# A change to a kernel

A Trainium2 kernel in raw Bass. Each change is traced through the code before it is run; then its result is given, and at the end why.

## The inputs

From the reference program:

~~~python
D_MODEL = 1024
BATCH = 1
SEQ = 1024
DEPTH = 1
MIX_WIDTH = D_MODEL
SGU_WIDTH = MIX_WIDTH // 2
SGU_GROUPS = 8
SGU_GROUP_DIM = SGU_WIDTH // SGU_GROUPS
CHUNK = 128
DIFF_WIDTH = MIX_WIDTH - SGU_WIDTH
DIFF_HEADS = 4
DIFF_HEAD_DIM = DIFF_WIDTH // (2 * DIFF_HEADS)
DIFF_V_DIM = 2 * DIFF_HEAD_DIM
Q_BLOCK = 128
REL_BUCKETS = 32
REL_MAX_DIST = 128
PEER_HEADS = 8
PEER_N_KEYS = 128
PEER_EXPERTS = PEER_N_KEYS * PEER_N_KEYS
PEER_TOPK = 16
PEER_KEY_DIM = 256
PEER_HALF = PEER_KEY_DIM // 2
PEER_TOKEN_BLOCK = 128
IN_COLS = 2 * SGU_WIDTH + 3 * DIFF_WIDTH
N_ADA = 6
EPS = 1e-6
kernel_name = "hybrid_sgu_diffattn_peer_block"
_drawn_inputs = setup_inputs
def setup_inputs(seed: int = 0) -> dict:
    key = jax.random.key(seed)
    ks = jax.random.split(key, 20)
    f32 = jnp.float32
    D = D_MODEL
    nrm = lambda k, shape, s: jax.random.normal(k, shape, f32) * s
    return {
        "x": nrm(ks[0], (BATCH, SEQ, D), 1.0),
        "c": nrm(ks[1], (BATCH, D), 1.0),
        "w_ada": nrm(ks[2], (DEPTH, D, N_ADA * D), 0.5 * D ** -0.5),
        "b_ada": nrm(ks[3], (DEPTH, N_ADA * D), 0.01),
        "norm_g": 1.0 + nrm(ks[4], (DEPTH, 4, D), 0.05),
        "w_in": nrm(ks[5], (DEPTH, D, IN_COLS), D ** -0.5),
        "sgu_ln_g": 1.0 + nrm(ks[6], (DEPTH, SGU_WIDTH), 0.05),
        "sgu_ln_b": nrm(ks[7], (DEPTH, SGU_WIDTH), 0.01),
        "sgu_w": nrm(ks[8], (DEPTH, SGU_GROUPS, CHUNK, CHUNK), CHUNK ** -0.5),
        "sgu_b": 1.0 + nrm(ks[9], (DEPTH, SGU_GROUPS, CHUNK), 0.1),
        "diff_lambda": nrm(ks[10], (DEPTH, 4, DIFF_HEAD_DIM), 0.1),
        "diff_subln_g": 1.0 + nrm(ks[11], (DEPTH, DIFF_V_DIM), 0.05),
        "rel_bias": nrm(ks[12], (REL_BUCKETS, DIFF_HEADS), 0.5),
        "w_out": nrm(ks[13], (DEPTH, MIX_WIDTH, D), MIX_WIDTH ** -0.5),
        "peer_w_query": nrm(ks[14], (DEPTH, D, PEER_HEADS * PEER_KEY_DIM), D ** -0.5),
        "peer_sub_keys": nrm(ks[15], (DEPTH, PEER_HEADS, 2, PEER_N_KEYS, PEER_HALF), PEER_HALF ** -0.5),
        "peer_u": nrm(ks[16], (DEPTH, PEER_EXPERTS, D), D ** -0.5),
        "peer_v": nrm(ks[17], (DEPTH, PEER_EXPERTS, D), D ** -0.5),
    }
def setup_inputs(seed=0):
    import zlib
    import numpy as np
    out = dict(_drawn_inputs(seed))
    spreads = {}
    factors = {'sgu_ln_b': 5.417}
    for name, (base, spread) in spreads.items():
        noise = np.random.default_rng([zlib.crc32(name.encode()), seed]).standard_normal(out[name].shape)
        drawn = base * np.exp(spread * noise) if base else spread * noise
        out[name] = __import__('jax').numpy.asarray(drawn.astype(out[name].dtype))
    for name, factor in factors.items():
        out[name] = (out[name] * factor).astype(out[name].dtype)
    return out
~~~

## The kernel

This version passes the check below. Parts that the changes do not touch are left out, as marked.

~~~python
import math
import concourse.bass as bass
from concourse import mybir
from contextlib import ExitStack
import numpy as np
F32 = mybir.dt.float32
F32R = mybir.dt.float32r
U32 = mybir.dt.uint32
I32 = mybir.dt.int32
ALU = mybir.AluOpType
ACT = mybir.ActivationFunctionType
AX = mybir.AxisListType
P = 128
D = 1024
DC = D // P
S = 1024
TT = S // P
HALF = 512
HEADS = 8
TOPK = 16
NKEY = 128
HC = 2 * HEADS
ETILES = NKEY
NQ = HC
LOWEST = -3.0e38
GT = 8
GBLK = 32
EPS = 1e-6
NG = 3
ND = TT - NG
T0 = NG * P
TD = ND * P
# ... lines 33 to 41 stand in the diff
    def __init__(self, nc, ctx, h_rows, u_rows, v_rows):
        sb = lambda n, s, d=F32: ctx.enter_context(nc.sbuf_tensor(n, s, d, side="right"))
# ... lines 44 to 50 stand in the diff
        self.index_ready = [sem(f"row_index_ready{i}") for i in range(NG)]
        self.fetched = [sem(f"fetched{i}") for i in range(NBUF)]
        self.consumed, self.gelu_done, self.coef_done = sem("row_consumed"), sem("row_gelu"), sem("row_coef")
    @staticmethod
    def step(n):
        return n // (NG * PICKS), n // PICKS % NG, n % PICKS
    def fetch(self, pool, nc, n):
        table, tile, k = self.step(n)
        if table == 0 and k % TOPK == 0:
            pool.wait_ge(self.index_ready[tile], k // TOPK + 1)
        if n >= NBUF:
            pool.wait_ge(self.consumed, n - NBUF + 1)
        rows = (self.u_rows, self.v_rows)[table]
        nc.gpsimd.indirect_dma_start(self.buf[:, n % NBUF], None, rows,
                                     bass.IndirectOffsetOnAxis(ap=self.at[:, tile, k:k + 1], axis=0)).then_inc(self.fetched[n % NBUF], 16)
# ... lines 66 to 72 stand in the diff
            nc.vector.tensor_tensor(self.act[:], self.act[:], self.gate[:], ALU.mult).then_inc(self.coef_done, 1)
            dve.wait_ge(self.coef_done, 1)
        dve.wait_ge(self.fetched[n % NBUF], 16 * (n // NBUF + 1))
        if n:
            dve.wait_ge(self.consumed, n)
        row, pick = self.buf[:, n % NBUF], self.act[:, tile, k:k + 1]
        if table == 0:
# ... lines 80 to 91 stand in the diff
            want = min(want, Rows.U_STEPS - done)
        elif gelu_at is None:
            gelu_at, want = e, 0
        steps.append((done, done + want))
        done += want
    return steps, done, gelu_at
class Chain:
    def __init__(self, eng, sem):
        self.eng, self.sem, self.n = eng, sem, 0
# ... lines 101 to 110 left out
def loop(nc, eng, start, end):
    return nc.Fori(start, end, engines=[eng.engine], hint_back_edge=True)
def route_and_up(nc, h_hi, h_lo, stage, columns, ident, cols, keys_t, v_cols, v_in, a_in, g_raw, g_in, scores, act_d, gate_d, rows):
    with ExitStack() as ctx:
        sb = lambda n, s, d=F32: ctx.enter_context(nc.sbuf_tensor(n, s, d))
        sem = lambda n: ctx.enter_context(nc.semaphore(n))
        raw, c_hi, c_lo = columns.raw, columns.hi, columns.lo
# ... lines 118 to 122 left out
        g_buf = sb("g_buf", [P, ETILES, GBLK])
# ... lines 124 to 137 left out
        pick = sb("pick", [P, 2, TOPK, TOPK])
# ... lines 139 to 163 left out
        dve_step = sem("dve_step")
        last_n = NQ + ETILES - 1
        steps, in_up, gelu_at = row_schedule()
# ... lines 167 to 171 left out
        def _(sp):
# ... lines 173 to 178 left out
            with loop(nc, sp, 0, HEADS) as u:
                load_ahead(2 * u, 0)
                for c in range(2):
                    sp.wait_ge(sc_copied, 2 * u + c + 1)
                    dst = scores[NG:, bass.ds(u, 1), :, c, :].rearrange("a h t n -> t (a h) n")
                    sp.dma_start(dst, sc_out[:, c, NG:]).then_inc(sc_stored[c], 16)
                load_ahead(2 * u + 1, 1)
            for c in range(2):
                sp.wait_ge(sc_stored[c], 16 * HEADS)
            def next_scores(i):
                if i >= 2:
                    sp.wait_ge(head_read, NG * HEADS + i - 1)
                sp.dma_start(sc_in[:, i % 2], heads[NG * HEADS + i]).then_inc(sc_loaded[i % 2], 16)
# ... lines 192 to 196 left out
            for e in range(ETILES):
# ... lines 198 to 204 left out
                if g == GROUPS + 4:
                    sp.wait_ge(g_stored, 16 * (GROUPS // 4))
                    for part in gate_parts(gate_d, 0):
                        sp.dma_start(g_raw[0][:, part[0]].rearrange("p b j t -> p b (j t)"), part[1]).then_inc(g_in[0], 16)
                sp.wait_ge(res_done, e + NQ + 1)
                sp.dma_start(act_d[e], res[:, e % 2, 0:TD]).then_inc(res_out[e % 2], 16)
            sp.wait_ge(lo_done, NQ + ETILES)
            for b in range(2):
                sp.dma_start(stage[:, (2 + b) * D:(3 + b) * D], v_cols[b]).then_inc(v_in[b], 16)
            for b in range(2):
                sp.wait_ge(res_out[b], 16 * ETILES // 2)
# ... lines 216 to 218 left out
        def _(act):
# ... lines 220 to 223 left out
            def queries(u):
# ... lines 225 to 231 left out
                for c in range(2):
                    act.wait_ge(sc_mm, 2 * u + c + 1)
                    act.wait_ge(sc_stored[c], 16 * u)
                    act.wait_ge(head_read, NG * u)
# ... lines 236 to 239 left out
            def gates_copy(g):
                if g == 0:
                    for c in range(2):
                        act.wait_ge(sc_stored[c], 16 * HEADS)
                    act.wait_ge(head_read, NG * HEADS)
# ... lines 245 to 249 left out
            def second_gates(g):
# ... lines 251 to 254 left out
                for half in range(2):
                    if g or half:
                        act.wait_ge(p_ready, 2 * g + half)
# ... lines 258 to 261 left out
                    act.wait_ge(d_ready, 2 * g + half + 1)
# ... lines 263 to 267 left out
            for e in range(ETILES):
# ... lines 269 to 271 left out
                if e == 2:
                    act.wait_ge(tile_routed, 1)
                    nc.scalar.activation(rows.gate[:], rows.gate[:], ACT.Exp).then_inc(exp_done, 1)
# ... lines 275 to 290 left out
        def _(pe):
            def up(n, b, halves=(0, 1), t0=T0, width=HD):
                pe.wait_ge(hi_done, n + 1)
                pe.wait_ge(lo_done, n + 1)
                if not isint(n) or n >= 2:
                    pe.wait_ge(res_done, n - 1)
                for k in range(DC):
                    for i, (w, h) in enumerate(((c_hi, h_hi), (c_hi, h_lo), (c_lo, h_hi))):
                        for half in halves:
                            a = t0 + half * width
                            mm = pe.matmul(ps_up[:, b, half, 0:width], w[:, b, k], h[:, k, a:a + width],
                                           start=(k == 0 and i == 0), stop=(k == DC - 1 and i == 2))
                mm.then_inc(up_done, 1)
            def head(u, first):
                for b in range(2):
                    n = 2 * u + b
                    up(n, b, halves=(1,) if first else (0, 1), t0=0, width=HALF)
# ... lines 308 to 319 left out
            with loop(nc, pe, 1, HEADS) as u:
                head(u, False)
            pe.wait_ge(sc_copied, 2 * HEADS)
            def turn(r, copied):
                pe.wait_ge(gates_done, r + 1)
                if copied is not None:
                    pe.wait_ge(g_copied, copied)
                for i in range(3):
                    mm = pe.transpose(ps_s[:, 1, i], rt[:, i], ident[:])
                mm.then_inc(turned, 1)
            def gates(g, b, after_turn=None):
                pe.wait_ge(p_ready, 2 * g + 2)
                pe.wait_ge(q_ready, g + 1)
                if after_turn is not None:
                    pe.wait_ge(turn_copied, after_turn)
                if not isint(g) or g >= 2:
                    pe.wait_ge(g_copied, g - 1)
                for t in range(GT):
                    mm = pe.matmul(ps_g[:, b, t], first_hot[:, b, t], second_gate[:, b, t], start=True, stop=True)
                mm.then_inc(g_done, 1)
            def pairs(s, first, last):
                with loop(nc, pe, first, last) as w:
                    for b in range(2):
                        up(16 * s + 2 * w + b + NQ, b)
# ... lines 344 to 363 stand in the diff
        def _(pool):
            nc.gpsimd.iota(iota_i[:], [[1, NKEY]], base=0, channel_multiplier=0).then_inc(consts, 1)
            pool.wait_ge(consts, 1)
            nc.gpsimd.tensor_copy(iota[:], iota_i[:]).then_inc(consts, 1)
            for n in range(in_up + NBUF):
                rows.fetch(pool, nc, n)
        @block.vector
        def _(dve):
            ch = Chain(dve, dve_step)
            def lo(n):
                dve.wait_ge(hi_done, n + 1)
                nc.vector.tensor_tensor(c_lo[:, n % 2], raw[:, n % 2], c_hi[:, n % 2].bitcast(F32), ALU.subtract).then_inc(lo_done, 1)
            def route(sc, idx_out, shifted_out):
# ... lines 377 to 394 left out
                ch.done(nc.vector.tensor_tensor(cand[:], top[:, 0].unsqueeze(2).to_broadcast([P, TOPK, TOPK]),
                                                top[:, 1].unsqueeze(1).to_broadcast([P, TOPK, TOPK]), ALU.add))
                flat = cand[:].rearrange("p a b -> p (a b)")
                flat2 = cand2[:].rearrange("p a b -> p (a b)")
                ch.sync()
                ch.done(nc.vector.max(best[:, 0:8], flat))
                ch.sync()
                ch.done(nc.vector.max_index(pos[:, 0:8], best[:, 0:8], flat))
                ch.done(nc.vector.match_replace(flat2, best[:, 0:8], flat, LOWEST))
# ... lines 404 to 412 left out
                ch.done(nc.vector.tensor_tensor(
                    pick[:], pos2[:].unsqueeze(3).to_broadcast([P, 2, TOPK, TOPK]),
                    iota[:, 0:TOPK].unsqueeze(1).unsqueeze(1).to_broadcast([P, 2, TOPK, TOPK]), ALU.is_equal))
                ch.sync()
                ch.done(nc.vector.tensor_tensor(pick[:], pick[:],
                                                topf[:].unsqueeze(2).to_broadcast([P, 2, TOPK, TOPK]), ALU.mult))
                ch.sync()
                ch.done(nc.vector.tensor_reduce(idx_out, pick[:], AX.X, ALU.add))
# ... lines 421 to 423 left out
            def row_head(tile, u):
                at = slice(u * TOPK, u * TOPK + TOPK)
                head = route([sc_out[:, c, tile] for c in range(2)], idx[:, :, at], rows.gate[:, tile, at])
                next(head)
                next(head)
                nc.vector.scalar_tensor_tensor(out=rows.at[:, tile, at], in0=idx[:, 1, at], scalar=float(NKEY), in1=idx[:, 0, at],
                                               op0=ALU.mult, op1=ALU.add).then_inc(rows.index_ready[tile], 1)
                dve.wait_ge(rows.index_ready[tile], u + 1)
            for u in range(HEADS):
                lo(2 * u + 2)
                dve.wait_ge(sc_copied, 2 * u + 2)
# ... lines 435 to 440 stand in the diff
                ch.reset()
            dve.sem_inc(tile_routed, 1)
            def normalise(out, e, count):
                ch.done(nc.vector.tensor_reduce(esum[:, 0:count], e, AX.X, ALU.add))
                ch.sync()
                ch.done(nc.vector.reciprocal(einv[:, 0:count], esum[:, 0:count]))
                ch.sync()
                ch.done(nc.vector.tensor_tensor(out, e, einv[:, 0:count].unsqueeze(2).to_broadcast([P, count, TOPK]), ALU.mult))
                ch.sync()
            def finish_gates(r):
                dve.wait_ge(exp_done, r + 2)
                if r >= 1:
                    dve.wait_ge(turned, r)
                ch.done(nc.vector.tensor_copy(rt[:, 0:2], idx[:]))
                normalise(rt[:, 2].rearrange("p (h k) -> p h k", h=HEADS), expd[:], HEADS)
                dve.sem_inc(gates_done, 1)
            def copy_turned(r):
# ... lines 458 to 463 left out
                ch.done(nc.vector.tensor_scalar(minus_gate_t[:], ps_s[:, 1, 2], -1.0, None, ALU.mult))
                ch.sync()
                dve.sem_inc(turn_copied, 1)
            def first_hots(g):
                if g >= 2:
                    dve.wait_ge(g_done, g - 1)
                t0 = GT * (g % 16)
                nc.vector.tensor_tensor(first_hot[:, g % 2], iota[:].unsqueeze(1).to_broadcast([P, GT, NKEY]),
# ... lines 472 to 481 stand in the diff
                if e // 16 < ND:
                    if e % 2 == 0:
                        i = e // 2
                        at = slice(i % HEADS * TOPK, i % HEADS * TOPK + TOPK)
                        dve.wait_ge(sc_loaded[i % 2], 16 * (i // 2 + 1))
                        head = route([sc_in[:, i % 2, c] for c in range(2)], idx[:, :, at], shifted[:, at])
# ... lines 488 to 501 stand in the diff
NGROUP = ETILES // GROUP
def gate_parts(gate_d, m):
    n = TD // GBLK // GROUP
    for i in range(GROUP):
        b = slice(n * i, n * i + n)
        yield b, gate_d[b, :, bass.ds(GROUP * m, GROUP), :].rearrange("b p j t -> p b (j t)")
def down_and_finish(nc, stage, act_d, gate_d, v_cols, v_in, a_in, g_raw, g_in, x_mid, gain, out, rows):
    with ExitStack() as ctx:
        sb = lambda n, s, d=F32: ctx.enter_context(nc.sbuf_tensor(n, s, d))
        sem = lambda n: ctx.enter_context(nc.semaphore(n))
        a_raw = stage[:, 0:2 * TD].rearrange("p (b t) -> p b t", b=2)
        x_rows = stage[:, 0:2 * D].rearrange("p (b n) -> p b n", b=2)
        v_raw = stage[:, 2 * D:4 * D].rearrange("p (b n) -> p b n", b=2)
        v_hi = sb("v_hi", [P, 2, GROUP, D], F32R)
        v_lo = sb("v_lo", [P, 2, GROUP, D], F32R)
# ... lines 517 to 523 stand in the diff
        rr = sb("y_rr", [P, TT])
        eps = sb("y_eps", [P, 1])
# ... lines 526 to 537 stand in the diff
            def gates_in(m, p, j):
                if j == 0 and not (isinstance(m, int) and m < 1):
                    sp.wait_ge(coef, GROUP * m)
                b, src = list(gate_parts(gate_d, m + 1))[j]
                sp.dma_start(g_raw[1 - p][:, b].rearrange("p b j t -> p b (j t)"), src).then_inc(g_in[1 - p], 16)
            def load(m, j):
                e = GROUP * m + j
                b = j % 2
                if isinstance(m, int) and m == 0 and j < 2:
                    return
                sp.wait_ge(coef_lo, e - 1)
                sp.dma_start(a_raw[:, b], act_d[bass.ds(e, 1)].rearrange("o p t -> (o p) t")).then_inc(a_in[b], 16)
                sp.wait_ge(vlo_done, e - 1)
                sp.dma_start(v_raw[:, b], v_cols[bass.ds(e, 1)].rearrange("o p d -> (o p) d")).then_inc(v_in[b], 16)
            def group(m, p, last=False):
                for j in range(GROUP):
# ... lines 554 to 559 stand in the diff
                group(2 * w, 0)
# ... lines 561 to 578 stand in the diff
            def split(m, p, j):
# ... lines 580 to 586 stand in the diff
            def two(w):
# ... lines 588 to 649 stand in the diff
                if j == 0:
                    dve.wait_ge(g_in[p], 16 * GROUP * (m // 2 + 1))
                dve.wait_ge(a_in[b], 16 * (2 * m + j // 2 + 1))
# ... lines 653 to 699 stand in the diff
DH = 64
VD = 128
NADA = 6
NW = 4
NL = 3
LAM_INIT = 0.8 - 0.6 * math.exp(-0.3 * 0)
RB = 32
RLEN = 3 * P - 1
SGU_G = 8
SW = 512
class Weights:
    def __init__(self, nc, ctx, w_in, stage):
        sb = lambda n, d=F32: ctx.enter_context(nc.sbuf_tensor(n, [P, 2, DC, COLW], d))
        sem = lambda n: ctx.enter_context(nc.semaphore(n))
        self.source = w_in
        self.raw = stage[:].rearrange("p (b k n) -> p b k n", b=2, k=DC)
        self.hi, self.lo = sb("wi_hi", F32R), sb("wi_lo", F32R)
# ... lines 717 to 725 left out
    def split_lo(self, nc, dve, g):
        dve.wait_ge(self.hi_done, g + 1)
        nc.vector.tensor_tensor(self.lo[:, g % 2], self.raw[:, g % 2], self.hi[:, g % 2].bitcast(F32), ALU.subtract).then_inc(self.lo_done, 1)
class Columns:
    def __init__(self, nc, ctx, stage):
        sem = lambda n: ctx.enter_context(nc.semaphore(n))
        self.raw = stage[:, 2 * D:4 * D].rearrange("p (b k n) -> p b k n", b=2, k=DC)
        self.hi, self.lo = (ctx.enter_context(nc.sbuf_tensor(n, [P, 2, DC, P], F32R)) for n in ("col_hi", "col_lo"))
        self.loaded = [sem("col_in0"), sem("col_in1")]
        self.hi_done, self.lo_done = sem("col_hi_done"), sem("col_lo_done")
        self.ps = ctx.enter_context(nc.psum_tensor("ps_up", [P, 2, 2, HALF], F32))
def modulate_and_norm(nc, x, c_col, w_ada, b_ada, g_col, ident, ones, c_silu, x_t, mod_cols, gain1, gain2, w, z_t, z_n):
    with ExitStack() as ctx:
        sb = lambda n, s, d=F32: ctx.enter_context(nc.sbuf_tensor(n, s, d))
        sems = []
        def sem(n):
            sems.append(ctx.enter_context(nc.semaphore("f1_" + n)))
            return sems[-1]
        wbuf, xs = z_t[:, 0:NW], z_n
        modb = (gain1, gain2)
        squares = w.raw[:, 0, 0:D // COLW].rearrange("p k n -> p (k n)")
# ... lines 747 to 759 left out
        x_ld = [sem(f"x_in{i}") for i in range(TT)]
        ready, silu_done, wide_done, ident_done = sem("ready"), sem("silu"), sem("wide"), sem("ident")
        chunk_used, mod_mm, mod_done, cols_mm, cols_done = map(sem, "chunk_used mod_mm mod_done cols_mm cols_done".split())
        sq_done, rt_done, inv_done, scaled, x_turned, x_copied = map(sem, "sq rt inv scaled turned copied".split())
        block = ctx.enter_context(nc.Block())
        @block.sync
        def _(sp):
            sp.dma_start(craw[:], c_col).then_inc(c_in, 16)
            for n in range(2 * DC):
# ... lines 769 to 771 left out
                if n == NW:
                    sp.dma_start(bias.rearrange("p a b -> p (a b)"), b_ada[0:1, 0:2 * D].to_broadcast([P, 2 * D])).then_inc(b_in, 16)
                    sp.dma_start(gcol[:], g_col).then_inc(g_in, 16)
            sp.wait_ge(sq_done, TT)
            w.load(sp, 0)
        @block.scalar
        def _(act):
# ... lines 779 to 786 left out
            for t in range(TT):
                act.wait_ge(x_ld[t], 16)
                if t >= 1:
                    act.wait_ge(sq_done, t)
                nc.scalar.activation(squares, xs[:, t], ACT.Square, accum_out=ssq[:, t:t + 1]).then_inc(sq_done, 1)
                act.wait_ge(sq_done, t + 1)
                nc.scalar.activation(root[:, t:t + 1], ssq[:, t:t + 1], ACT.Sqrt, bias=eps[:], scale=1.0 / D).then_inc(rt_done, 1)
# ... lines 794 to 836 left out
        def _(dve):
# ... lines 838 to 841 left out
            def scale_rows(t):
                dve.wait_ge(rt_done, t + 1)
                nc.vector.reciprocal(inv[:, t:t + 1], root[:, t:t + 1]).then_inc(inv_done, 1)
                dve.wait_ge(inv_done, t + 1)
                nc.vector.tensor_scalar(xs[:, t], xs[:, t], inv[:, t:t + 1], None, ALU.mult).then_inc(scaled, 1)
            for i in range(2):
# ... lines 848 to 854 left out
                nc.vector.tensor_tensor(modb[i][:], ps_m[:].rearrange("p a b -> p (a b)"), bias[:, i], ALU.add).then_inc(mod_done, 1)
            dve.wait_ge(cols_mm, 2)
            dve.wait_ge(g_in, 16)
            nc.vector.scalar_tensor_tensor(out=mod_cols[:, 0], in0=ps_c[:, :, 0], scalar=1.0, in1=gcol[:, 0],
                                           op0=ALU.add, op1=ALU.mult).then_inc(cols_done, 1)
            w.split_lo(nc, dve, 0)
    return sems
def affine_cols(nc, dve, out, src, scale, shift, step, before):
    nc.vector.tensor_tensor(out, src, scale.unsqueeze(2).to_broadcast([P, DC, P]), ALU.mult).then_inc(step, 1)
    dve.wait_ge(step, before + 1)
    nc.vector.tensor_tensor(out, out, shift.unsqueeze(2).to_broadcast([P, DC, P]), ALU.add).then_inc(step, 1)
def in_project(nc, w, w_ada, b_ada, norm_g, g_col, ident, ones, c_silu, x_t, mod_cols, gain1, gain2, h_hi, h_lo, z_t, z_n, sgu_ln, spent):
    with ExitStack() as ctx:
        sb = lambda n, s, d=F32: ctx.enter_context(nc.sbuf_tensor(n, s, d))
        sem = lambda n: ctx.enter_context(nc.semaphore("f2_" + n))
        NG = 10
# ... lines 871 to 878 left out
        ps = ctx.enter_context(nc.psum_tensor("ps_z", [P, 2, 2, HALF], F32))
# ... lines 880 to 882 left out
        part = [z_n[:, NW], z_n[:, NW + 1]]
# ... lines 884 to 890 left out
        sliced, mod_mm, summed, mod_done, cols_mm, cols_done = map(sem, "sliced mod_mm summed mod_done cols_mm cols_done".split())
        block = ctx.enter_context(nc.Block())
        @block.sync
        def _(sp):
# ... lines 895 to 900 left out
            def rows(r):
                if r in (1, 2):
                    sp.wait_ge(mod_done, r + 1)
                sp.dma_start(bias_at[r], b_ada[0:1, (2 + r) * D:(3 + r) * D].to_broadcast([P, D])).then_inc(bias_in, 16)
                if r < 2:
                    sp.dma_start(norm_gain, norm_g[2 * r + 1:2 * r + 2, :].to_broadcast([P, D])).then_inc(gain_in, 16)
            first, second = range(NW), range(NW, DC)
# ... lines 908 to 931 left out
        def _(act):
# ... lines 933 to 936 left out
            for g in range(NG):
                for j in range(2 if g < 6 else 4):
                    m = 2 * g + j if g < 6 else 12 + 4 * (g - 6) + j
                    act.wait_ge(mm_done, m + 1)
                    if g < 6:
                        func = ACT.Gelu_apprx_tanh if m < 4 else ACT.Copy
                        nc.scalar.activation(z_t[:, m], ps[:, j], func).then_inc(copied, 1)
# ... lines 944 to 959 left out
        def _(pe):
            passes = ((w.hi, h_hi), (w.hi, h_lo), (w.lo, h_hi))
            def features(v, b):
                pe.wait_ge(w.lo_done, 2 * v + b + 1)
                for j in range(2):
                    m = 4 * v + 2 * b + j
                    first = isinstance(v, int) and b == 0
# ... lines 967 to 992 left out
            def total(r, b):
                pe.wait_ge(sliced, DC * r + DC)
                pe.wait_ge(mod_done, r + 1)
                for half in range(2):
                    mm = pe.matmul(ps_m[:, half], ones[:], part[b][:, half * HALF:half * HALF + HALF], start=True, stop=True)
                mm.then_inc(mod_mm, 1)
# ... lines 999 to 1015 left out
        def _(dve):
# ... lines 1017 to 1020 left out
            for k in range(DC):
                nc.vector.tensor_scalar(x_t[:, k], x_t[:, k], mod_cols[:, 0, k:k + 1], mod_cols[:, 1, k:k + 1],
                                        ALU.mult, ALU.add).then_inc(h_full, 1)
# ... lines 1024 to 1027 left out
            def row(r):
                dst = part[r % 2]
                for k in range(DC):
                    n = DC * r + k
                    dve.wait_ge(w_ld[n % NW], 16 * (n // NW + 1))
                    if k == 0:
                        if r >= 2:
                            dve.wait_ge(mod_mm, r - 1)
                        nc.vector.tensor_scalar(dst, chunk[n % NW], c_silu[:, 0:1], None, ALU.mult).then_inc(sliced, 1)
                    else:
                        dve.wait_ge(sliced, n)
                        nc.vector.scalar_tensor_tensor(out=dst, in0=chunk[n % NW], scalar=c_silu[:, k:k + 1], in1=dst,
                                                       op0=ALU.mult, op1=ALU.add).then_inc(sliced, 1)
            def finish(r):
                dve.wait_ge(mod_mm, r + 1)
                dve.wait_ge(bias_in, 16 * (r + 1) if r < 2 else 16 * ROWS)
                gain = (gain1, gain2)[r][:] if r < 2 else bias_at[r]
                nc.vector.tensor_tensor(gain, ps_m[:].rearrange("p a b -> p (a b)"), bias_at[r], ALU.add).then_inc(summed, 1)
                if r < 2:
                    dve.wait_ge(summed, r + 1)
                    dve.wait_ge(gain_in, 16 * (r + 1))
                    nc.vector.tensor_tensor(gain, gain, norm_gain, ALU.mult).then_inc(mod_done, 1)
                else:
                    dve.wait_ge(summed, r + 1)
# ... lines 1052 to 1063 left out
            nc.vector.scalar_tensor_tensor(out=mod_cols[:, 2], in0=ps_c[:, :, 0], scalar=1.0, in1=gcol[:, 2],
                                           op0=ALU.add, op1=ALU.mult).then_inc(cols_done, 1)
# ... lines 1066 to 1087 left out
def mix(nc, z_t, z_n, stage, sgu_wt, sgu_b, lam_p, subln_col, rel_bias, bucket_hot, tbl_d, ident, cat_hi, cat_lo, w_out, wo_ld):
    with ExitStack() as ctx:
        sb = lambda n, s, d=F32: ctx.enter_context(nc.sbuf_tensor(n, s, d))
        sem = lambda n: ctx.enter_context(nc.semaphore("mx_" + n))
# ... lines 1092 to 1142 left out
        def _(sp):
# ... lines 1144 to 1148 left out
            for half in range(2):
                src = sgu_b.rearrange("(a b) t -> b a t", b=2)[half:half + 1].to_broadcast([DH, SGU_G // 2, P])
                sp.dma_start(bt[half * DH:half * DH + DH], src).then_inc(bt_ld, 16)
            sp.wait_ge(tb_copied, HEADS_A)
            rows = logit_row[:, 0:HEADS_A * HALF].rearrange("p (h m) -> p h m", h=HEADS_A)
            sp.dma_start(tbl_d.rearrange("h p m -> p h m"), rows[:, :, 0:RLEN]).then_inc(tb_st, 16)
# ... lines 1155 to 1158 left out
            for k in range(2):
                sp.dma_start(stage[:, (2 + k) * D:(3 + k) * D], w_out[:, k]).then_inc(wo_ld[k], 16)
# ... lines 1161 to 1169 left out
        def _(act):
# ... lines 1171 to 1190 left out
            def exps(w, m):
                n = (ORDER[m][1] + 1) * P
                act.wait_ge(max_done, PAIR * w + m + 1)
                for c in range(2):
                    nc.scalar.activation(logit[:, m % NL, c, 0:n], logit[:, m % NL, c, 0:n], ACT.Exp, bias=nmax[:, m % 2, c:c + 1],
                                         accum_out=ssum[:, m % 2, c:c + 1]).then_inc(exp_done, 1)
# ... lines 1197 to 1202 left out
            def squares(w, m):
# ... lines 1204 to 1208 left out
                nc.scalar.activation(sq_row[:], o_all[:, i, bass.ds(col * VD, VD)], ACT.Square,
                                     accum_out=osq[:, i, bass.ds(col, 1)]).then_inc(sq_sum, 1)
# ... lines 1211 to 1232 left out
        def _(pe):
# ... lines 1234 to 1268 left out
            def turn(w, m):
                pe.wait_ge(comb_done, PAIR * w + m + 1)
                if m:
                    pe.wait_ge(t_copied, PAIR * w + m)
                for j in range(ORDER[m][1] + 1):
                    mm = pe.transpose(ps_t[:, j], att[:, m % 2, j * P:j * P + P], ident[:])
                mm.then_inc(t_done, 1)
# ... lines 1276 to 1305 left out
        def _(dve):
# ... lines 1307 to 1312 left out
            nc.vector.tensor_reduce(lamd[:], lamw[:], AX.X, ALU.add).then_inc(ready, 1)
            nc.vector.tensor_scalar(sgs[:], sg[:], 1.0 - LAM_INIT, None, ALU.mult).then_inc(ready, 1)
# ... lines 1315 to 1320 left out
            def mixed(c):
# ... lines 1322 to 1325 left out
                nc.vector.tensor_tensor(a, ps_l[:, c % 2, 0:SW].rearrange("p (g t) -> p g t", g=4), bt[:], ALU.add).then_inc(mix_b, 1)
                dve.wait_ge(mix_b, c + 1)
                nc.vector.tensor_tensor(a, a, z_t[:, 0:4, c * P:c * P + P], ALU.mult).then_inc(mix_u, 1)
# ... lines 1329 to 1342 left out
            def near(w, m):
# ... lines 1344 to 1349 left out
                nc.vector.tensor_tensor(logit[:, m % NL, :, k0:k0 + width], ps_near[:, :, 0:width], bias, ALU.add).then_inc(near_done, 1)
            def maximum(w, m):
# ... lines 1352 to 1358 left out
                nc.vector.tensor_scalar(nmax[:, m % 2], mx[:, m % 2], -1.0, None, ALU.mult).then_inc(max_done, 1)
            def combine(w, m):
# ... lines 1361 to 1373 left out
                nc.vector.scalar_tensor_tensor(out=att[:, b, 0:n], in0=logit[:, m % NL, 1, 0:n], scalar=fac[:, b:b + 1],
                                               in1=logit[:, m % NL, 0, 0:n], op0=ALU.mult, op1=ALU.add).then_inc(comb_done, 1)
            def output(w, m):
                dve.wait_ge(o_mm, PAIR * w + m + 1)
                col = (2 * w + ORDER[m][0]) * VD
                nc.vector.tensor_scalar(o_all[:, ORDER[m][1], bass.ds(col, VD)], ps_o[:, m % 2, 0:VD], sinv[:, m % 2, 0:1], None,
                                        ALU.mult).then_inc(o_done, 1)
            ch.reset()
            dve.sem_inc(pair_free, 1)
            with loop(nc, dve, 0, HEADS_A // 2) as w:
                nc.vector.tensor_scalar(pair_qk[:, 0:2], z_t[:, bass.ds(4 + 2 * w, 2)], DH ** -0.5, None, ALU.mult).then_inc(pair_ready, 1)
# ... lines 1385 to 1415 left out
def out_project_and_norm(nc, x, w_out, h_hi, h_lo, mod_cols, gain1, ident, stage, wo_ld, cols, columns, x_mid, h_rows):
    with ExitStack() as ctx:
        sb = lambda n, s, d=F32: ctx.enter_context(nc.sbuf_tensor(n, s, d))
        sem = lambda n: ctx.enter_context(nc.semaphore("op_" + n))
# ... lines 1420 to 1429 left out
        ps_y = columns.ps
# ... lines 1431 to 1433 left out
        w_hid, w_lod, y_mm, ysq, yrt, yin, y_gain, x_new = map(sem, "w_hi w_lo y_mm ysq yrt yin y_gain x_new".split())
# ... lines 1435 to 1501 left out
        def _(pe):
# ... lines 1503 to 1513 left out
            def turn(t):
                pe.wait_ge(xr_done, t + 1)
                if t >= 2:
                    pe.wait_ge(hf_done, 2 * (t - 2) + 1)
                    pe.wait_ge(rows_done, min(t - 1, NG))
                for k in range(DC):
                    mm = pe.transpose(ps_x[:, t % 2, k], xr[:, t % 2, k * P:k * P + P], ident[:])
                mm.then_inc(xt_done, 1)
# ... lines 1522 to 1596 left out
def layout(d):
# ... lines 1598 to 1600 left out
    rows = [0, 1, 2, 5, 3, 4]
# ... lines 1602 to 1627 left out
def build(nc, t, scratch="Internal"):
    dram = lambda n, s: nc.dram_tensor(n, s, F32, kind=scratch).ap()
    x_mid = dram("x_mid", (S, D))
# ... lines 1631 to 1634 left out
    with ExitStack() as ctx:
        sb = lambda n, s, d=F32: ctx.enter_context(nc.sbuf_tensor(n, s, d))
# ... lines 1637 to 1640 left out
        with ExitStack() as inner:
# ... lines 1642 to 1648 left out
            with nc.sbuf_tensor("z_t", [P, 12, S], F32) as z_t, nc.sbuf_tensor("z_n", [P, TT, 2 * SW], F32) as z_n:
# ... lines 1650 to 1667 left out
            rows = Rows(nc, ctx, h_rows, t["u_rows"], t["v_cols"].rearrange("j p d -> (j p) d"))
# ... lines 1669 to 1680 left out
~~~

## The check

Each version is built for the chip and then run in the instruction-level simulator with its race detector on. The run must end, and the outputs must be finite and agree with the reference within bounds. A version can fail by a data race, a semaphore race, a deadlock, NaN or inf, wrong values, a read of memory that it has not written, or a refusal by the build. The simulator fills memory that was never written with NaN and refuses most reads of bytes that still belong to an earlier tile. The race detector takes semaphore waits and drains, with what follows from them, as order. Queue order serves between TensorE's matmuls and transposes, except in the row-tile case below; on another engine it does not order a compute instruction's write after an earlier compute instruction's read, whatever the distance. It also counts as data races, when nothing orders them, two engines on one PSUM bank and 32-partition quadrant, reads included; two matmuls from different row tiles of one tiling mode into one bank and quadrant; and two Pool instructions in which different Q7 cores both read or both write the same 16 partitions, the cores being counted from each operand's start partition. A wait on an engine's compute instruction covers its earlier compute instructions. Most reads of SBUF or PSUM bytes last written under another tensor's name are refused, padding included.

## Change 1, to the kernel above

~~~diff
--- before.py
+++ after.py
@@ -33,9 +33,10 @@
 HD = TD // 2
 NBUF = 4
 PICKS = HEADS * TOPK
-HEAD_STEPS = 1
+HEAD_STEPS = 2
 GROUPS = ND * P // GT
-LAG = 18
+LAG = 19
+HELD = min(ND, 4) - (ND > 4)
 class Rows:
     STEPS = 2 * NG * PICKS
     U_STEPS = NG * PICKS
@@ -44,7 +45,6 @@
         sem = lambda n: ctx.enter_context(nc.semaphore(n))
         self.h, self.u_rows, self.v_rows = h_rows, u_rows, v_rows
         self.buf = sb("fetched", [P, NBUF, D])
-        self.acc = sb("row_sum", [P, NG, D])
         self.at = sb("row_index", [P, NG, PICKS], U32)
         self.gate = sb("row_gate", [P, NG, PICKS])
         self.act = sb("row_act", [P, NG, PICKS])
@@ -66,7 +66,7 @@
     def gelu(self, act, nc):
         act.wait_ge(self.consumed, self.U_STEPS)
         nc.scalar.activation(self.act[:], self.act[:], ACT.Gelu_apprx_tanh).then_inc(self.gelu_done, 1)
-    def use(self, dve, nc, n):
+    def use(self, dve, nc, n, total=None):
         table, tile, k = self.step(n)
         if n == self.U_STEPS:
             dve.wait_ge(self.gelu_done, 1)
@@ -80,12 +80,12 @@
             nc.vector.tensor_tensor_reduce(out=row, in0=row, in1=self.h[:, tile], scale=1.0, scalar=0.0,
                                            op0=ALU.mult, op1=ALU.add, accum_out=pick).then_inc(self.consumed, 1)
         elif k == 0:
-            nc.vector.tensor_scalar(self.acc[:, tile], row, pick, None, ALU.mult).then_inc(self.consumed, 1)
+            nc.vector.tensor_scalar(total[:, tile], row, pick, None, ALU.mult).then_inc(self.consumed, 1)
         else:
-            nc.vector.scalar_tensor_tensor(out=self.acc[:, tile], in0=row, scalar=pick, in1=self.acc[:, tile],
+            nc.vector.scalar_tensor_tensor(out=total[:, tile], in0=row, scalar=pick, in1=total[:, tile],
                                            op0=ALU.mult, op1=ALU.add).then_inc(self.consumed, 1)
 def row_schedule():
-    per_slot = [3] * ETILES
+    per_slot = [2] * 16 + [2, 3] * 32 + [4] * 16 + [4, 3] * 16
     done, steps, gelu_at = HEAD_STEPS * HEADS, [], None
     for e, want in enumerate(per_slot):
         if done < Rows.U_STEPS:
@@ -344,20 +344,21 @@
             pairs(0, 0, 8)
             for i in range(16):
                 up(16 + i + NQ, i % 2)
-                if i == 0:
+                if i >= LAG - 16:
+                    gates(16 + i - LAG, (i - LAG) % 2)
+                if i == LAG - 18:
                     turn(0, None)
-                elif i >= 2:
-                    gates(16 + i - LAG, i % 2)
             with loop(nc, pe, 2, ND + 1) as s:
                 for i in range(16):
                     up(16 * s + i + NQ, i % 2)
-                    gates(16 * s + i - LAG, i % 2, s if i == 1 else None)
-                    if i == 0:
-                        turn(s - 1, 16 * s - LAG)
-            for i in range(2):
-                up(16 * (ND + 1) + i + NQ, i)
-                gates(16 * (ND + 1) + i - LAG, i)
-            pairs(ND + 1, 1, 8)
+                    gates(16 * s + i - LAG, (i - LAG) % 2, s if i == LAG - 17 else None)
+                    if i == LAG - 18:
+                        turn(s - 1, 16 * s + i - LAG)
+            for i in range(4):
+                up(16 * (ND + 1) + i + NQ, i % 2)
+                if i < LAG - 16:
+                    gates(16 * (ND + 1) + i - LAG, (i - LAG) % 2)
+            pairs(ND + 1, 2, 8)
             for s in range(ND + 2, 8):
                 pairs(s, 0, 8)
         @block.gpsimd
@@ -435,6 +436,8 @@
                 row_head(0, u)
                 lo(2 * u + 3)
                 for tile in range(1, NG):
+                    if u == HEADS - 1 and tile == NG - 1:
+                        lo(2 * u + 4)
                     row_head(tile, u)
                 for n in range(HEAD_STEPS * u, HEAD_STEPS * u + HEAD_STEPS):
                     rows.use(dve, nc, n)
@@ -472,10 +475,10 @@
                                         idx_t[:, 0, t0:t0 + GT].unsqueeze(2).to_broadcast([P, GT, NKEY]), ALU.is_equal).then_inc(q_ready, 1)
             head = None
             for e in range(ETILES):
-                if e >= 1 and e + NQ + 1 <= last_n:
+                if e >= 2 and e + NQ + 1 <= last_n:
                     lo(e + NQ + 1)
                 r = e // 16 - 1
-                if e % 16 == 1 and 0 <= r < ND:
+                if e % 16 == LAG - 17 and 0 <= r < ND:
                     copy_turned(r)
                 if 0 <= e - LAG + 1 < GROUPS:
                     first_hots(e - LAG + 1)
@@ -488,14 +491,14 @@
                     next(head)
                     if e % 16 == 15:
                         dve.sem_inc(tile_routed, 1)
+                if e % 16 == 0 and 0 <= r < ND:
+                    finish_gates(r)
                 for n in range(*steps[e]):
                     rows.use(dve, nc, n)
                 if e == 4:
                     dve.wait_ge(exp_done, 1)
                     gates = rows.gate[:].rearrange("p g (h k) -> p (g h) k", k=TOPK)
                     normalise(gates, gates, NG * HEADS)
-                if e % 16 == 0 and 0 <= r < ND:
-                    finish_gates(r)
                 if e % 4 == 3:
                     ch.reset()
 GROUP = 4
@@ -517,7 +520,7 @@
         c_hi = sb("coef_hi", [P, 2, GROUP, TD], F32R)
         c_lo = sb("coef_lo", [P, 2, GROUP, TD], F32R)
         acc = sb("acc", [P, ND, D])
-        total = lambda t: rows.acc[:, t] if t < NG else acc[:, t - NG]
+        row_sum = sb("row_sum", [P, NG, D])
         gained = rows.buf[:, 0:2]
         ss = sb("y_ss", [P, TT])
         rs = sb("y_rs", [P, TT])
@@ -526,12 +529,21 @@
         ps = ctx.enter_context(nc.psum_tensor("ps_y", [P, 4, 2, HALF], F32))
         coef, coef_hi, coef_lo = sem("coef"), sem("coef_hi_done"), sem("coef_lo_done")
         vhi_done, vlo_done = sem("vhi_done"), sem("vlo_done")
-        y_mm, y_added = sem("y_mm"), sem("y_added")
+        group_mm, turn_mm, held_mm, turn_added = sem("group_mm"), sem("turn_mm"), sem("held_mm"), sem("turn_added")
         eps_ready = sem("y_eps_ready")
         x_in = [sem("x_in0"), sem("x_in1")]
         sq_done, root_done, inv_done, out_ready = sem("sq_done"), sem("root_done"), sem("inv_done"), sem("out_ready")
         stored = sem("stored")
         dve_step = sem("dve_step_b")
+        in_up, gelu_at = row_schedule()[1:]
+        turns = ND - HELD
+        tile_order = {0: [0, 1, 2, 3], 2: [HELD, 0, HELD + 1, 1, 2]}[turns]
+        final = list(range(NG)) + [NG + d for d in tile_order]
+        slot = lambda d: ps[:, min(d, HELD)]
+        flat = lambda d: slot(d).rearrange("p a b -> p (a b)")
+        is_held = lambda t: NG <= t < NG + HELD
+        summed = lambda t: row_sum[:, t] if t < NG else flat(t - NG) if is_held(t) else acc[:, t - NG]
+        result = lambda t: row_sum[:, t] if t < NG else acc[:, t - NG]
         block = ctx.enter_context(nc.Block())
         @block.sync
         def _(sp):
@@ -554,6 +566,7 @@
                     load(m, j)
                     if not last:
                         gates_in(m, p, j)
+            sp.wait_ge(rows.consumed, Rows.U_STEPS)
             group(0, 0)
             group(1, 1)
             with loop(nc, sp, 1, NGROUP // 2 - 1) as w:
@@ -561,18 +574,17 @@
                 group(2 * w + 1, 1)
             group(NGROUP - 2, 0)
             group(NGROUP - 1, 1, last=True)
-            sp.wait_ge(y_mm, ND * (NGROUP - 1))
-            for t in range(TT):
-                if t >= 2:
-                    sp.wait_ge(out_ready, t - 1)
+            for i, t in enumerate(final):
+                if i >= 2:
+                    sp.wait_ge(out_ready, i - 1)
                 else:
                     sp.wait_ge(coef_lo, ETILES)
-                sp.dma_start(x_rows[:, t % 2], x_mid[t * P:t * P + P]).then_inc(x_in[t % 2], 16)
-                if t >= 1:
-                    sp.wait_ge(out_ready, t)
-                    sp.dma_start(out[(t - 1) * P:t * P], total(t - 1)).then_inc(stored, 16)
+                sp.dma_start(x_rows[:, i % 2], x_mid[t * P:t * P + P]).then_inc(x_in[i % 2], 16)
+                if i >= 1:
+                    sp.wait_ge(out_ready, i)
+                    sp.dma_start(out[final[i - 1] * P:final[i - 1] * P + P], result(final[i - 1])).then_inc(stored, 16)
             sp.wait_ge(out_ready, TT)
-            sp.dma_start(out[(TT - 1) * P:TT * P], total(TT - 1)).then_inc(stored, 16)
+            sp.dma_start(out[final[-1] * P:final[-1] * P + P], result(final[-1])).then_inc(stored, 16)
             sp.wait_ge(stored, 16 * TT)
         @block.scalar
         def _(act):
@@ -580,7 +592,7 @@
                 b = j % 2
                 act.wait_ge(v_in[b], 16 * (2 * m + j // 2 + 1))
                 if not (isinstance(m, int) and m < 2):
-                    act.wait_ge(y_mm, ND * (m - 1))
+                    act.wait_ge(group_mm, m - 1)
                 nc.scalar.activation(v_hi[:, p, j], v_raw[:, b], ACT.Copy).then_inc(vhi_done, 1)
                 act.wait_ge(coef, GROUP * m + j + 1)
                 nc.scalar.activation(c_hi[:, p, j], a_raw[:, b], ACT.Copy).then_inc(coef_hi, 1)
@@ -588,62 +600,81 @@
                 for p in range(2):
                     for j in range(GROUP):
                         split(2 * w + p, p, j)
+            if gelu_at is None:
+                rows.gelu(act, nc)
             two(0)
             with loop(nc, act, 1, NGROUP // 2) as w:
                 two(w)
             act.wait_ge(eps_ready, 1)
-            for t in range(TT):
+            for i, t in enumerate(final):
                 if t < NG:
                     act.wait_ge(rows.consumed, Rows.STEPS)
+                elif is_held(t):
+                    act.wait_ge(held_mm, t - NG + 1)
                 else:
-                    act.wait_ge(y_added, ND * (NGROUP - 1) + t - NG + 1)
-                if t >= 2:
-                    act.wait_ge(sq_done, t - 1)
-                nc.scalar.activation(v_raw[:, t % 2], total(t), ACT.Square, accum_out=ss[:, t:t + 1]).then_inc(sq_done, 1)
-                act.wait_ge(sq_done, t + 1)
+                    act.wait_ge(turn_added, turns * (NGROUP - 1) + t - NG - HELD + 1)
+                if i >= 2:
+                    act.wait_ge(sq_done, i - 1)
+                nc.scalar.activation(v_raw[:, i % 2], summed(t), ACT.Square, accum_out=ss[:, t:t + 1]).then_inc(sq_done, 1)
+                act.wait_ge(sq_done, i + 1)
                 nc.scalar.activation(rs[:, t:t + 1], ss[:, t:t + 1], ACT.Sqrt, bias=eps[:], scale=1.0 / D).then_inc(root_done, 1)
         @block.tensor
         def _(pe):
-            def products(t, q, j):
-                p = q % 2
+            def products(d, p, j, opens, closes):
                 for i, (c, v) in enumerate(((c_hi, v_hi), (c_hi, v_lo), (c_lo, v_hi))):
                     for half in range(2):
-                        mm = pe.matmul(ps[:, (ND * q + t) % 4, half], c[:, p, j, t * P:t * P + P],
-                                       v[:, p, j, half * HALF:half * HALF + HALF],
-                                       start=(j == 0 and i == 0), stop=(j == GROUP - 1 and i == 2))
+                        mm = pe.matmul(slot(d)[:, half], c[:, p, j, d * P:d * P + P], v[:, p, j, half * HALF:half * HALF + HALF],
+                                       start=opens and j == 0 and i == 0, stop=closes and j == GROUP - 1 and i == 2)
                 return mm
-            def group(m, q, first=0):
-                for t in range(first, ND):
-                    pe.wait_ge(coef_lo, GROUP * m + GROUP)
-                    pe.wait_ge(vlo_done, GROUP * m + GROUP)
-                    pe.wait_ge(y_added, ND * m + t - 3)
+            def tile(m, p, d, first=False, last=False):
+                if d >= HELD:
+                    if not (isinstance(m, int) and m == 0 and d == HELD):
+                        pe.wait_ge(turn_added, turns * m + d - HELD)
                     for j in range(GROUP):
-                        mm = products(t, q, j)
-                    mm.then_inc(y_mm, 1)
+                        mm = products(d, p, j, True, True)
+                    mm.then_inc(turn_mm, 1)
+                    return
+                for j in range(GROUP):
+                    mm = products(d, p, j, first, last)
+                if last:
+                    mm.then_inc(held_mm, 1)
+                elif d == tile_order[-1]:
+                    mm.then_inc(group_mm, 1)
+            def group(m, p, last=False):
+                pe.wait_ge(coef_lo, GROUP * m + GROUP)
+                pe.wait_ge(vlo_done, GROUP * m + GROUP)
+                for d in tile_order:
+                    tile(m, p, d, last=last)
+            at_once = [HELD, 0, 1] if turns else tile_order
             for j in range(GROUP):
                 pe.wait_ge(coef_lo, j + 1)
                 pe.wait_ge(vlo_done, j + 1)
-                for t in range(4):
-                    mm = products(t, 0, j)
-                    if j == GROUP - 1:
-                        mm.then_inc(y_mm, 1)
-            group(0, 0, first=4)
-            for m in range(1, 4):
-                group(m, m)
-            with loop(nc, pe, 1, NGROUP // 4) as w:
-                for q in range(4):
-                    group(4 * w + q, q)
+                for d in at_once:
+                    mm = products(d, 0, j, True, d >= HELD)
+                    if j == GROUP - 1 and d >= HELD:
+                        mm.then_inc(turn_mm, 1)
+            if turns:
+                tile(0, 0, HELD + 1)
+                tile(0, 0, 2, first=True)
+            else:
+                mm.then_inc(group_mm, 1)
+            with loop(nc, pe, 0, NGROUP // 2 - 1) as w:
+                group(2 * w + 1, 1)
+                group(2 * w + 2, 0)
+            group(NGROUP - 1, 1, last=True)
         @block.vector
         def _(dve):
             nc.vector.memset(eps[:], EPS).then_inc(eps_ready, 1)
-            def add(m, t):
-                part = ps[:, (ND * m + t) % 4].rearrange("p a b -> p (a b)")
-                dve.wait_ge(y_mm, ND * m + t + 1)
+            def add(m, i):
+                d = HELD + i
+                dve.wait_ge(turn_mm, turns * m + i + 1)
                 if m == 0:
-                    nc.vector.tensor_copy(acc[:, t], part).then_inc(y_added, 1)
+                    nc.vector.tensor_copy(acc[:, d], flat(d)).then_inc(turn_added, 1)
                     return
-                dve.wait_ge(y_added, ND * m - ND + t + 1)
-                nc.vector.tensor_tensor(acc[:, t], part, acc[:, t], ALU.add).then_inc(y_added, 1)
+                dve.wait_ge(turn_added, turns * (m - 1) + i + 1)
+                nc.vector.tensor_tensor(acc[:, d], flat(d), acc[:, d], ALU.add).then_inc(turn_added, 1)
+            def use(n):
+                rows.use(dve, nc, n, row_sum)
             def product(m, p, j, i=None):
                 b = j % 2
                 e = GROUP * m + j
@@ -653,47 +684,49 @@
                 a = a_raw[:, b].rearrange("p (k t) -> p k t", t=GBLK)
                 nc.vector.tensor_tensor(a, a, g_raw[p][:, :, j], ALU.mult).then_inc(coef, 1)
                 if i is not None:
-                    rows.use(dve, nc, i)
+                    use(i)
                 dve.wait_ge(vhi_done, e + 1)
                 nc.vector.tensor_tensor(v_lo[:, p, j], v_raw[:, b], v_hi[:, p, j].bitcast(F32), ALU.subtract).then_inc(vlo_done, 1)
                 if i is not None:
-                    rows.use(dve, nc, i + 1)
+                    use(i + 1)
                 dve.wait_ge(coef_hi, e + 1)
                 nc.vector.tensor_tensor(c_lo[:, p, j], a_raw[:, b], c_hi[:, p, j].bitcast(F32), ALU.subtract).then_inc(coef_lo, 1)
             for j in range(GROUP):
                 product(0, 0, j)
-            first = done = row_schedule()[1]
+            done = in_up
             def due(m, j):
-                return first + (Rows.STEPS - first) * (GROUP * m + j + 1) // (GROUP * NGROUP - GROUP)
+                return in_up + (Rows.STEPS - in_up) * (GROUP * m + j + 1) // (GROUP * NGROUP - GROUP)
             for m in range(NGROUP - 1):
                 for j in range(GROUP):
                     pair = done + 2 <= due(m, j)
                     product(m + 1, (m + 1) % 2, j, done if pair else None)
                     done += 2 * pair
-                    for t in range(ND * j // GROUP, ND * (j + 1) // GROUP):
-                        add(m, t)
+                    if j % 2 == 0 and j // 2 < turns:
+                        add(m, j // 2)
                     while done < due(m, j):
-                        rows.use(dve, nc, done)
+                        use(done)
                         done += 1
-            for t in range(TT):
-                if t >= NG:
-                    add(NGROUP - 1, t - NG)
-                    dve.wait_ge(y_added, ND * (NGROUP - 1) + t - NG + 1)
+            for i, t in enumerate(final):
+                if t < NG:
+                    dve.wait_ge(rows.consumed, Rows.STEPS)
+                elif is_held(t):
+                    dve.wait_ge(sq_done, i + 1)
                 else:
-                    dve.wait_ge(rows.consumed, Rows.STEPS)
-                if t >= 2:
-                    dve.wait_ge(out_ready, t - 1)
-                nc.vector.tensor_tensor(gained[:, t % 2], total(t), gain[:], ALU.mult).then_inc(dve_step, 1)
-                dve.wait_ge(root_done, t + 1)
+                    add(NGROUP - 1, t - NG - HELD)
+                    dve.wait_ge(turn_added, turns * (NGROUP - 1) + t - NG - HELD + 1)
+                if i >= 2:
+                    dve.wait_ge(out_ready, i - 1)
+                nc.vector.tensor_tensor(gained[:, i % 2], summed(t), gain[:], ALU.mult).then_inc(dve_step, 1)
+                dve.wait_ge(root_done, i + 1)
                 nc.vector.reciprocal(rr[:, t:t + 1], rs[:, t:t + 1]).then_inc(inv_done, 1)
-                dve.wait_ge(inv_done, t + 1)
-                dve.wait_ge(dve_step, t + 1)
-                dve.wait_ge(x_in[t % 2], 16 * (t // 2 + 1))
-                nc.vector.scalar_tensor_tensor(out=total(t), in0=gained[:, t % 2], scalar=rr[:, t:t + 1], in1=x_rows[:, t % 2],
+                dve.wait_ge(inv_done, i + 1)
+                dve.wait_ge(dve_step, i + 1)
+                dve.wait_ge(x_in[i % 2], 16 * (i // 2 + 1))
+                nc.vector.scalar_tensor_tensor(out=result(t), in0=gained[:, i % 2], scalar=rr[:, t:t + 1], in1=x_rows[:, i % 2],
                                                op0=ALU.mult, op1=ALU.add).then_inc(out_ready, 1)
         @block.gpsimd
         def _(pool):
-            for n in range(row_schedule()[1] + NBUF, Rows.STEPS):
+            for n in range(in_up + NBUF, Rows.STEPS):
                 rows.fetch(pool, nc, n)
 COLW = 256
 HEADS_A = 4
~~~

### Trace

1. The hunks, in order.
 - Constants: HEAD_STEPS 1→2, LAG 18→19, new HELD = min(5,4)-1 = 3.
 - Rows: `acc` removed; `use` takes `total`.
 - `row_schedule`: new `per_slot`.
 - PE in route_and_up: gates and turn shifted, parity `(i - LAG) % 2`, a 4-step tail, `pairs(ND + 1, 2, 8)`.
 - DVE head: `lo(2 * u + 4)` at u=7, tile 2. DVE loop: lo from e≥2, `copy_turned` at e%16==2, `finish_gates` ahead of `use`.
 - down_and_finish: `row_sum`; semaphores group_mm, turn_mm, held_mm, turn_added; final order; SP wait on consumed; late gelu on ACT; PE held PSUM tiles; DVE add, use and finish.

2. Schedule. 16+64+16+32 = 128 slots, with 32+160+64+112 = 368 steps. Add HEAD_STEPS*HEADS = 16: total 384 = U_STEPS. At e=127 done is 381 and want is 3, so `gelu_at` stays None and in_up = 384. No n≥384 reaches `use` in route_and_up, so `total=None` is never indexed. Pool fetches 0..387 there; fetch 387 waits consumed 384, which the last use gives. Head uses n=0..15 lie in tile 0, k<16, needing `index_ready[0]` ≥ 1 only.

3. Late gelu. ACT runs `rows.gelu(act, nc)` ahead of `two(0)`, waiting consumed 384, already reached. DVE `use(384)` waits gelu_done 1, and gelu depends on nothing in the second block: no cycle. The unseen ACT line that calls gelu in the first block is not printed.

4. lo order. lo(18) formerly ran at e=1; now in the head at u=7, and e=2 gives lo(19). Every n appears once, ascending. Does lo(18) overwrite `c_lo[:, 0]` while up(16) reads it? It waits hi_done 19, and hi(18) overwrites `c_hi[:, 0]`, which the same up(16) reads, so the order is carried by whatever guards hi(18). Could it hang? up(16) needs hi_done 17, lo_done 17 (lo(16), at the start of u=7), res_done 15 and sc_copied 16, all available before row_head(2,7). ACT's wait on tile_routed comes only at e==2; `gates_copy(0)`, which waits head_read 24, belongs to g=0. The SP lines that load column 18 are left out; the printed `next_scores` waits on head_read 25 only for i≥2. No printed cycle exists, though the SP ordering is a residual uncertainty.

5. LAG on PE. Segment s=1: i=1 turn(0); i=3 gates(0, b=-16%2=0); i=15 gates(12, 0). s=2, i=0: gates(13, b=-19%2=1). s=2, i=1: gates(14,0), then turn(1, copied 14); i=2: gates(15,1) waits turn_copied 2. The old code had gates(14), turn(1,14), gates(15) waiting 2: the same order one slot later. s=5, i=15 gives g=76; the tail gives 77, 78, 79 with b=1,0,1. GROUPS = 80, all covered. ups: tail e=96..99, `pairs(6,2,8)` e=100..111. No gap.

6. LAG on DVE. first_hots(g) runs at e=g+18. copy_turned(r) runs at 16r+18, after first_hots(16r-1) at 16r+17 and before first_hots(16r). finish_gates(0) at e=16 feeds turn(0) at PE e=17, copied at DVE e=18. DVE's lo(35) at e=18 needs up(33), issued before that turn. In the first segment, does gates(1) overwrite the turned data? It waits q_ready 2, issued after copy_turned(0) on DVE. finish_gates keeps its place after the `next(head)` of that slot; only `use`, which touches no Chain, now follows it. ACT's left-out lines use g and LAG out of sight.

7. PE held tiles. ps is 8 banks; slots 0..2 hold d=0..2, slot 3 serves d=3 and d=4. Opening: d=3,0,1 over j=0..3, start at j=0,i=0, each half its own 2 KiB bank, so no `first_mm` clears another group's bits (the Trainium skill's PSUM page: the zero region is one bank). Then d=4 waits turn_added 1; d=2 with first=True increments group_mm to 1. Loop w=0..14 covers m=1..30; m=31 is last. Only the first group starts held banks; d=0,1,2 each open once.

8. Slot 3 reuse. m=1: d=3 waits turn_added 2, d=4 waits 3. m=31: 62 and 63. DVE add(m,0) falls at j=0, add(m,1) at j=2, with turn_mm waits 2m+1, 2m+2. add(m,0) needs group m, whose coef_lo 4m+4 was issued the trip before; no cycle.

9. Operand buffers. ACT split(m) waits group_mm m-1 for m≥2. The increment sits on d=2, last in tile_order, and matmuls complete in order, so groups 0..m-2 have finished reading v_hi and c_hi parity p. DVE writes v_lo and c_lo after vhi_done and coef_hi, inheriting that. Split(31) needs 30, reached.

10. row_sum. First written by `tensor_scalar` at k==0 of each tile in use(384), (512), (640), under its own name, before accumulation. It moves 12 KiB out of Rows into this function: the peak here is the same sum, and the first function shrinks. Last due: floor(384*123/124)=380, then 384; the last two uses follow product(31,3). So consumed 768 covers the last v_lo read before ACT writes squares into `v_raw`, and the last row read before `gained` overwrites buf.

11. Finish. final = 0,1,2,6,3,7,4,5. i=3: add(31,0) waits turn_mm 63 and turn_added 61, raises it to 63; PE d=4 then proceeds. i=4: t=3, ACT waits held_mm 1, given before d=4. i=5: add(31,1) to 64. i=6,7 need held_mm 2,3. No cycle. Bank sharing by ACT and DVE on a held slot: DVE waits `sq_done` i+1 before reading flat(d), so ACT has finished. ACT's next held read is another slot; PE writes other banks.

12. Writes of result: row_sum or acc[3], acc[4] are read by ACT's Square; DVE's writing instruction waits root_done i+1, after that Square. Held results go to acc[0..2], otherwise unread. x_rows overlap a_raw; SP waits coef_lo 128, and later out_ready i-1. Stores take final[i-1] rows after out_ready i. `gained` slot reuse waits out_ready i-1. The removed y_mm wait guarded no byte in x_rows.

13. Weighing. No fault follows from printed lines. The riskiest new access is ACT and DVE both reading held PSUM banks, closed by `dve.wait_ge(sq_done, i + 1)` and held_mm; next is the early lo(18), resting partly on unseen loads. The forecast is a pass.

Verdict before the run: it passes the check (chance of passing: 80 in 100).

### Result

The version passed the check.

## Why change 1 passed

A near version failed with a data race:

~~~text
PsumBankConflict: PSUM bank conflict (core 0): DVE READ(ps_y) and the earlier Activation READ(ps_y) both use PSUM bank 0, partitions 0-31, and nothing orders them: the earlier instruction is Activation instruction #2243 and engine DVE is only synchronized with Activation instructions through #2242.
Prior Instruction I-17318 : ACT Activation wait:S[sq_done]>=3 out=[dt.float32@stage_set+2048:[[4096, 128], [1, 1024]], dt.float32@y_ss_set+3:[[8, 128], [1, 1]]] in=[dt.float32@ps_y_set:[[4096, 128], [1, 1024]], 0, 1, 0] func=ActivationFunctionType.Square  update:S[sq_done]++1
[cut]
~~~

From that version to this one:

~~~diff
--- before.py
+++ after.py
@@ -711,5 +711,5 @@
                     dve.wait_ge(rows.consumed, Rows.STEPS)
                 elif is_held(t):
-                    dve.wait_ge(held_mm, t - NG + 1)
+                    dve.wait_ge(sq_done, i + 1)
                 else:
                     add(NGROUP - 1, t - NG - HELD)
~~~

The easiest place to break is the finish, where a held tile stays in PSUM and two engines read it: ACT's `Square` on `summed(t)` and DVE's `tensor_tensor(gained[:, i % 2], summed(t), ...)`. For 3 ≤ t ≤ 5 both read `flat(t - NG)`, hence the same banks.

Here DVE first runs `dve.wait_ge(sq_done, i + 1)`. ACT's Square for that i raises `sq_done` to i + 1, so the two reads are ordered. ACT itself waited `held_mm`, so the wait also covers the last matmuls into the tile.

The near version had `dve.wait_ge(held_mm, t - NG + 1)` instead, the same event that releases ACT. Its message names Activation instruction #2243: a Square waiting `sq_done` ≥ 3, writing `y_ss` column 3 and reading `ps_y` from its start. That is t = 3, i = 4, slot 0, bank 0. DVE was synchronised only through #2242, likely by the previous trip's `root_done` wait. The DVE instruction is not printed; likely it is the gain multiply.

The deciding rule, that two engines' reads of one bank and quadrant must be ordered, stands in the stated check and the message. The Trainium skill's PSUM page agrees: a ScalarE read against a VectorE read raises `PSUM_COLLISION` on trn2. Neither version was run on a chip.

The trace in hindsight. The forecast was right. Step 11 decided it: it found ACT and DVE on one held slot and closed the pair with the `sq_done` i+1 wait; the near run confirms that this line carries the order. Recounted: 368 + 16 = 384 steps; gates 77, 78, 79 in the tail of 80 groups; `turn_added` 62 and 63 at m=31; final order 0, 1, 2, 6, 3, 7, 4, 5. Steps 3, 4 and 6 partly rested on left-out lines: the first block's call of gelu, the loads and guard of hi(18), and ACT's use of LAG. The pass settles the doubt about the early lo(18) for this build in the simulator.

To carry over. When a change lets finished sums stay in PSUM and be read there by both ACT and DVE, check that one reader waits for the other's completion, not merely that both wait for the matmul.
